# A change to a kernel

A Trainium2 kernel in raw Bass. Each change is traced through the code before it is run; then its result is given, and at the end why.

## The inputs

From the reference program:

~~~python
D_MODEL = 1024
BATCH = 1
SEQ = 256
DEPTH = 2
CHUNK = 64
CONV_CH = 512
CONV_WIDTH = 3
GLA_HEADS = 4
GLA_DK = 64
GLA_DV = 128
GLA_KW = GLA_HEADS * GLA_DK
GLA_VW = GLA_HEADS * GLA_DV
GATE_RANK = 16
GATE_NORMALIZER = 16.0
GATE_LOG_MIN = -1.0
MIX_WIDTH = CONV_CH + GLA_VW
IN_WIDTH = 3 * CONV_CH + 2 * GLA_KW + 2 * GLA_VW + GATE_RANK
IN_SPLITS = (
    CONV_CH,
    2 * CONV_CH,
    3 * CONV_CH,
    3 * CONV_CH + GLA_KW,
    3 * CONV_CH + 2 * GLA_KW,
    3 * CONV_CH + 2 * GLA_KW + GLA_VW,
    3 * CONV_CH + 2 * GLA_KW + 2 * GLA_VW,
)
D_FF = 2816
N_EXPERTS = 8
TOP_K = 2
D_FF_EXPERT = 2816
N_DENSE = (DEPTH + 1) // 2
N_MOE = DEPTH // 2
DEEPNORM_ALPHA = (2.0 * DEPTH) ** 0.25
DEEPNORM_BETA = (8.0 * DEPTH) ** -0.25
LN_EPS = 1e-5
RMS_EPS = 1e-6
N_A = DEPTH // 2
N_B = DEPTH - N_A
PLE_DIM = 256
FOX_HEADS = 16
FOX_HEAD_DIM = D_MODEL // FOX_HEADS
FOX_IN = 3 * D_MODEL + FOX_HEADS
FOX_GATE_BIAS = 3.0
MLA_HEADS = 16
QK_NOPE_DIM = 128
BLOCK_Q = 128
def setup_inputs(seed=0):
    out = dict(first_inputs(seed))
    for name, value in second_inputs(seed + 1).items():
        if name != "x":
            out[name + "_2"] = value
    return out
def setup_inputs(seed=0):
    import zlib
    import numpy as np
    out = dict(_drawn_inputs(seed))
    spreads = {}
    factors = {'gk_b': 8.0,
     'gla_norm_w': 5.828,
     'ple_b_gate_2': 8.0,
     'fox_b_f_2': 44.576,
     'mla_q_norm_2': 8.0,
     'kv_norm_2': 8.0}
    for name, (base, spread) in spreads.items():
        noise = np.random.default_rng([zlib.crc32(name.encode()), seed]).standard_normal(out[name].shape)
        drawn = base * np.exp(spread * noise) if base else spread * noise
        out[name] = __import__('jax').numpy.asarray(drawn.astype(out[name].dtype))
    for name, factor in factors.items():
        out[name] = (out[name] * factor).astype(out[name].dtype)
    return out
~~~

## The kernel

This version passes the check below. Parts that the changes do not touch are left out, as marked.

~~~python
from contextlib import ExitStack
from functools import partial
import numpy as np
import concourse.bass as bass
from concourse import mybir
F32 = mybir.dt.float32
F32R = mybir.dt.float32r
U32 = mybir.dt.uint32
ALU = mybir.AluOpType
ACT = mybir.ActivationFunctionType
AX = mybir.AxisListType
P = 128
# ... lines 13 to 96 left out
for _name, _w in (("ident", P), ("shift1", P), ("shift2", P), ("cross1", P), ("cross2", P), ("cum", P),
# ... lines 98 to 101 left out
NCONST = _col
def constants():
    c = np.zeros((P, NCONST), np.float32)
# ... lines 105 to 109 left out
    put("ident", j == i)
# ... lines 111 to 182 left out
def build(nc, I, out):
# ... lines 184 to 209 left out
    with ExitStack() as ctx:
        def sb(name, cols, dt=F32, rows=P):
            return ctx.enter_context(nc.sbuf_tensor(name, [rows, cols], dt))
        def sem(name):
            return ctx.enter_context(nc.semaphore(name))
# ... lines 215 to 222 left out
        con = sb("con", NCONST)
# ... lines 224 to 286 left out
        def C(name):
            a, b = CONST_COLS[name]
            return con[:, a:b]
        ident, ones = C("ident"), C("ones")
# ... lines 291 to 349 left out
        fgate_lo = split_tensor("fox_gate_lo", KD * FOX_H, arena_at + 4 * (BIG + 15616))
        gt = area(BIG, T, D)
        bgate = area(BIG + 5120, D)
        ptok = area(7168, T, S)
        pT = area(BIG + 3584, 2, S)
        ple_proj = pack[:, 0:2 * D].rearrange("p (k c) -> p k c", k=2)
        pbT = hT[:, :].rearrange("p (i b q) -> p i b q", i=2, b=4)
        hid = hbuf[:, :].rearrange("p (b t f) -> p b t f", b=2, t=T)
        gated = hbuf[:, :].rearrange("p (b c) -> p b c", b=2)
        sgt = sg[:, :].rearrange("p (t f) -> p t f", t=T)
        stats = small[:, 0:24].rearrange("p (t c s) -> p t c s", t=T, c=2)
        mv = small[:, 24:28].rearrange("p (t c) -> p t c", t=T)
        ve = small[:, 28:36].rearrange("p (t h) -> p t h", t=T)
        rstd = small[:, 36:44].rearrange("p (t h) -> p t h", t=T)
        ssq = small[:, 44:52].rearrange("p (t h) -> p t h", t=T)
        dec = small[:, 52:60].rearrange("p (t a c) -> p t a c", t=T, a=2)
        condT = small[:, 60:68]
        one = small[0:1, 68:69]
        c_row = hbuf[0:1, :]
        nmax = small[:, 76:78]
        rsum = small[:, 80:112].rearrange("p (t h) -> p t h", t=T)
        rinv = small[:, 112:144].rearrange("p (t h) -> p t h", t=T)
        mod_cols = small[:, 276:292].rearrange("p (g b) -> p g b", g=4)
        logit = small[:, 144:160].rearrange("p (t e) -> p t e", t=T)
        gate_T = hbuf[0:FOX_H, 0:S]
        logit_T = hbuf[0:EXPERTS, 0:S]
        top8 = small[:, 160:176].rearrange("p (t e) -> p t e", t=T)
        gap = small[:, 176:178]
        fullest = small[:, 272:273]
        e2 = small[:, 178:180]
        w1 = small[:, 180:182]
        w2 = small[:, 182:184]
        idxf = small[:, 184:200].rearrange("p (t e) -> p t e", t=T)
        route = small[:, 200:216].rearrange("p (t e) -> p t e", t=T)
        rtmp = small[:, 216:232].rearrange("p (t e) -> p t e", t=T)
        slotid = rtmp
        slot_w = small[:, 248:250]
        member = small[:, 232:248].rearrange("p (t e) -> p t e", t=T)
        amax = small[:, 256:272].rearrange("p (i h) -> p i h", i=PROBS)
        g_done = sem("g_done")
        g_read = sem("g_read")
        t_done = sem("t_done")
        t_evac = sem("t_evac")
        acc_done = sem("acc_done")
        acc_free = sem("acc_free")
        down_used = sem("down_used")
        act_ready = sem("act_ready")
        dve_ready = sem("dve_ready")
        pool_ready = sem("pool_ready")
        src_ready = sem("src_ready")
        dve_step = sem("dve_step")
        act_step = sem("act_step")
        wide_full = [sem(f"wide_full{i}") for i in range(RW)]
        wide_full2 = [sem(f"wide_full2_{i}") for i in range(RW)]
        down_full = [sem(f"down_full{i}") for i in range(RD)]
        s_con = sem("con_loaded")
        s_x = sem("x_loaded")
        s_c = sem("c_loaded")
        s_rout = sem("router_loaded")
        s_bias = [sem(f"ada_bias_group{group}_loaded") for group in range(3)]
        s_gk = sem("gate_params_loaded")
        rows_out = sem("ada_rows_kept")
        rows_in = sem("ada_rows_spread")
        mini_full = [sem(f"ada_rows_loaded{i}") for i in range(RD)]
        c_turned = sem("c_turned")
        one_ready = sem("one_ready")
        dq_done = sem("mla_queries_down")
        dq_read = sem("mla_queries_down_read")
        s_gla = sem("gla_params_loaded")
        s_low = sem("gla_low_weights_loaded")
        gla_low_hi = sem("gla_low_hi_ready")
        gla_low_lo = sem("gla_low_lo_ready")
        gla_low = sem("gla_low_product")
        gla_low_T = sem("gla_low_read")
        gla_logit = sem("gla_logits")
        gla_log = sem("gla_log_terms_ready")
        gla_gk = sem("gla_gates_ready")
        gla_dec = sem("gla_decay_sums")
        gla_dec_ready = sem("gla_decays_ready")
        gla_cum = sem("gla_running_sums")
        gla_exp = sem("gla_exponentials_ready")
        gla_scaled = sem("gla_q_k_scaled")
        gla_turned = sem("gla_q_k_turned")
        gla_turns = sem("gla_q_k_turns_read")
        gla_scores = sem("gla_scores")
        gla_masked = sem("gla_scores_masked")
        gla_kv = sem("gla_chunk_states")
        gla_state = sem("gla_states_ready")
        gla_out = sem("gla_heads_out")
        gla_squares = sem("gla_squares_summed")
        gla_normed = sem("gla_heads_normed")
        gla_silu = sem("gla_silu_ready")
        gla_y = sem("gla_half_ready")
        gla_z = sem("conv_terms_ready")
        gla_conv = sem("conv_sums")
        gla_conv_read = sem("conv_sums_read")
        s_ln = sem("ln_params_loaded")
        gate_hi_ready = sem("fox_gate_hi_ready")
        gate_lo_ready = sem("fox_gate_lo_ready")
        gate_logits = sem("fox_gate_logits_by_head")
        gate_logits_read = sem("fox_gate_logits_by_head_read")
        gate_done = sem("fox_gate_logits_done")
        gate_cleared = sem("fox_gate_sums_cleared")
        gate_summed = sem("fox_gate_sums_done")
        gate_turned = sem("fox_gate_sums_read")
        gate_low = sem("fox_gate_sums_low_ready")
        kv_done = sem("latent_products_done")
        kv_squared = sem("latent_squares_summed")
        kv_hi_ready = sem("latent_w_hi_ready")
        kv_lo_ready = sem("latent_w_lo_ready")
        kv_read = sem("latent_read")
# ... lines 461 to 563 left out
            at = (slice(None), slice(4 * b, 4 * b + 4), slice(t * P, (t + 1) * P))
            hi, lo = (v[:, :].rearrange("p (k s) -> p k s", s=S)[at] for v in ((uh, ul) if fox else (yh, yl)))
            return hi, lo, A[:, 2 * t + b if fox else b, :].rearrange("p (k s) -> p k s", k=4)
        def flat(ap):
            return {2: lambda a: a, 3: lambda a: a.rearrange("p a b -> p (a b)")}[len(ap.shape)](ap)
        def swiglu(arg):
            if arg == "dense":
                return I["ffn_w_gate"][0], I["ffn_w_up"][0], I["ffn_w_down"][0]
            name, i = arg
            w = I[f"{name}_w_in_2"][i]
            return w[:, 0:FF], w[:, FF:2 * FF], I[f"{name}_w_out_2"][i]
        block = ctx.enter_context(nc.Block())
        @block.sync
        def _(sp):
            released = []
            state_w = {"w": 0}
            def wait_slot(half=1):
                w = state_w["w"]
                if w >= RW:
                    s, v = released[w - RW]
                    if s is lo_ready and half == 0:
                        v -= 2
                    sp.wait_ge(s, v)
            def fill(view_k, kt, cols, freed_by):
                w = state_w["w"]
                dst = wide[w % RW][:, 0:kt * cols].rearrange("p (k c) -> p k c", k=kt)
                cut = (kt + 1) // 2
                wait_slot(0)
                sp.dma_start(dst[:, 0:cut], view_k[:, 0:cut]).then_inc(wide_full[w % RW], 16)
                wait_slot()
                sp.dma_start(dst[:, cut:kt], view_k[:, cut:kt]).then_inc(wide_full2[w % RW], 16)
                released.append(freed_by)
                state_w["w"] = w + 1
            def kview(w_ap):
                return w_ap.rearrange("(k p) c -> p k c", p=P)
            def ada_row(l, group, k):
                return kview(I["ada_w"][l])[:, k, group * ADA_COLS:(group + 1) * ADA_COLS]
            def fill_mini(l, i, group, k, used):
                if used:
                    sp.wait_ge(ada_used, ADA_ROWS * l + used)
                sp.dma_start(down[i % RD][:, :], ada_row(l, group, k)).then_inc(mini_full[i % RD], 16)
            def fill_ada(l):
                for i in range(2):
                    if l:
                        sp.wait_ge(lo_ready, n.lo)
                    fill_mini(l, i, 0, GROUP_0_DOWN[i], 0)
                for h, k in enumerate(GROUP_0_WIDE):
                    w = state_w["w"]
                    wait_slot(h % 2)
                    full = (wide_full, wide_full2)[h % 2]
                    sp.dma_start(wide[w % RW][:, h % 2 * ADA_COLS:(h % 2 + 1) * ADA_COLS], ada_row(l, 0, k)) \
                        .then_inc(full[w % RW], 16)
# ... lines 616 to 625 stand in the diff
                    kview(I["w_out"][l])[:, :, (c - 6) * 512:(c - 5) * 512]
                wait_slot(half)
                rows = slice(4 * half, 4 * half + 4)
                sp.dma_start(wide[w % RW][:, :].rearrange("p (k c) -> p k c", k=KD)[:, rows], v[:, rows]) \
                    .then_inc((wide_full, wide_full2)[half][w % RW], 16)
                if half:
                    released.append((lo_ready, n.lo + 4 * c + 4))
                    state_w["w"] = w + 1
            def load_up(slot, gate, up, at):
                gv = wide[slot][:, :].rearrange("p (k h f) -> p k h f", k=KD, h=2)
                sp.dma_start(gv[:, :, 0], kview(gate)[:, :, bass.ds(at, FU)]).then_inc(wide_full[slot], 16)
                sp.dma_start(gv[:, :, 1], kview(up)[:, :, bass.ds(at, FU)]).then_inc(wide_full2[slot], 16)
            def load_down(dslot, dn, at):
                sp.dma_start(down[dslot][:, :].rearrange("p (f c) -> p f c", f=2),
                             dn[bass.ds(at, FU), :].rearrange("(f p) c -> p f c", p=P)).then_inc(down_full[dslot], 16)
            for index, (kind, arg, n, _) in enumerate(steps):
                behind_moe = index == MOE_AT + 3
                if kind == "ada":
                    fill_ada(arg)
                elif kind == "gla":
                    for what, at, half in MIXER_LOADS:
                        if what == "chunk":
                            mixer_half(arg, at, half, n)
                        else:
                            fill_mini(arg, 4 + at, 1 + at // KD, at % KD, (7, 8)[at] if at < 2 else 7 + at)
                elif kind == "out1" and arg[0] == "w_out":
                    pass
                elif kind in ("out1", "out2"):
                    name, i = arg
                    w_ap = {"w_out": I["w_out"], "fox": I["fox_w_o_2"], "mla": I["mla_w_o_2"]}[name][i]
                    v, kt = kview(w_ap), (KD if kind == "out1" else 2 * KD)
                    cols = WSLOT // kt
                    for c in range(D // cols):
                        fill(v[:, :, c * cols:(c + 1) * cols], kt, cols, (lo_ready, n.lo + 4 * c + 4))
                elif kind == "ffn":
                    gate, up, dn = swiglu(arg)
                    def step_in(j, c):
                        if j >= RW:
                            sp.wait_ge(lo_ready, up_pieces(c - RW, 3) + n.lo)
                        elif j and behind_moe:
                            sp.wait_ge(wide_full2[n.w % RW], NEED_WIDE * (n.w // RW + 1))
                        load_up((n.w + j) % RW, gate, up, c * FU)
                        if j:
                            down_in(j - 1, c - 1)
                    def down_in(j, c):
                        if j >= RD:
                            sp.wait_ge(lo_ready, down_pieces(c - RD, 1, NU) + n.lo)
                        elif n.lo:
                            sp.wait_ge(lo_ready, n.lo)
                            if arg == "dense":
                                sp.wait_ge(ada_used, ADA_ROWS)
                        load_down((n.d + j) % RD, dn, c * FU)
# ... lines 678 to 683 left out
                    with sp.Fori(0, (NU - 3) // 2) as i:
# ... lines 685 to 690 left out
                elif kind == "moe":
                    gates, ups, dns = I["moe_w_gate"][0], I["moe_w_up"][0], I["moe_w_down"][0]
                    sp.wait_ge(ada_used, ADA_ROWS * DEPTH)
                    def load_piece(p, at):
# ... lines 695 to 698 left out
                        sp.wait_ge(lo_ready, n.lo + (before + 1 if before >= 0 else (0 if j >= 4 or what == "down" else -4)))
                        if what == "down":
                            row = u * WCOLS + q * P
                            sp.dma_start(dst, dns[2 * p + e, row:row + P, :]).then_inc(full, 16)
                        elif what == "both":
                            halves = dst.rearrange("p (k h f) -> p k h f", k=2, h=2)
                            for h, part in enumerate((gates, ups)):
                                sp.dma_start(halves[:, :, h], kview(part[2 * p + e])[:, 2 * q:2 * q + 2, u * WCOLS:FF]) \
                                    .then_inc(full, 16)
                        else:
                            part = (gates if what == "gate" else ups)[2 * p + e]
                            sp.dma_start(dst.rearrange("p (k f) -> p k f", k=2),
# ... lines 711 to 723 left out
                elif kind == "kvdown":
                    fill(kview(I["kv_w_down_2"]), KD, KVLORA + ROPE, (kv_lo_ready, 2))
                elif kind == "fox":
                    v = kview(I["fox_w_in_2"][0])
                    for c, at in enumerate(FOX_CHUNKS):
                        fill(v[:, :, at * 512:(at + 1) * 512], KD, 512, (lo_ready, n.lo + 4 * c + 4))
                elif kind == "mla":
                    kv = I["kv_w_up_2"].rearrange("(k p) h d -> p k (h d)", p=P)
                    fill(kv[:, :, 0:2048], 2, 2048, (g_done, n.g + 12))
                    fill(kview(I["mla_w_dq_2"][0]), KD, QLORA, (dq_done, 2))
                    fill(kv[:, :, 2048:4096], 2, 2048, (g_done, n.g + 24))
                    v = I["mla_w_uq_2"][0].rearrange("(k p) h d -> p k (h d)", p=P)
# ... lines 736 to 738 left out
                elif kind == "ple":
                    v = kview(I["ple_w_gate_2"][arg])
                    for c in range(2):
                        fill(v[:, :, c * 512:(c + 1) * 512], KD, 512, (lo_ready, n.lo + 4 * c + 4))
            for t in range(T):
                sp.wait_ge(src_ready, tallies[-1].src - T + t + 1)
                sp.dma_start(out[0, t * P:(t + 1) * P, :], x[:, t, :]).then_inc(s_out, 16)
            sp.wait_ge(s_out, 16 * T)
        @block.tensor
        def _(pe):
# ... lines 749 to 773 left out
            def transposes(tg, blocks):
                open_t(tg)
                for b, block_in in enumerate(blocks):
                    last = nc.tensor.transpose(TB[:, tg % 2, b * P:(b + 1) * P], block_in, ident)
# ... lines 778 to 825 left out
            def keep_clock(count, bank, cols=512):
                for _ in range(count):
                    mm(bank[:, 0:cols], ident, con[:, 0:cols], True, True)
# ... lines 829 to 975 left out
            def run(n, units, walk, past, first_of, last_of, fresh_acc):
# ... lines 977 to 1014 left out
                def turn(j, c):
# ... lines 1016 to 1018 left out
                    for f in range(2):
                        for t in range(T):
                            last = nc.tensor.transpose(TB[:, (n.tg + j) % 2, f * S + t * P:f * S + (t + 1) * P],
                                                       hid[:, 0, t, tok(f)], ident)
# ... lines 1023 to 1032 left out
            def run_dense(n, second_half, latent, late):
# ... lines 1034 to 1134 left out
                def turn(j, c):
# ... lines 1136 to 1138 left out
                    for f in range(2):
                        for t in range(T):
                            last = nc.tensor.transpose(TB[:, (n.tg + j) % 2, f * S + t * P:f * S + (t + 1) * P],
                                                       hid[:, 0, t, tok(f)], ident)
                    last.then_inc(t_done, 1)
                def turn_tile(t):
# ... lines 1145 to 1147 left out
                    for f in range(2):
                        last = nc.tensor.transpose(TB[:, tg % 2, f * S + t * P:f * S + (t + 1) * P], hid[:, 0, t, tok(f)],
                                                   ident)
# ... lines 1151 to 1200 left out
            def run_packed(n):
# ... lines 1202 to 1225 left out
                def turn(p, e, u):
# ... lines 1227 to 1232 left out
                    for f in range(unit_chunks(u)):
                        last = nc.tensor.transpose(TB[:, unit % 2, tok(f)], gated[:, unit % 2, tok(f)], ident)
                    last.then_inc(moe_turned, 1)
                def turn_picks(p):
                    for e in range(2):
                        for t in range(T):
                            last = nc.tensor.transpose(TB[:, 1, tok(2 * e + t)],
                                                       pick[:, t * S + e * P:t * S + e * P + P].bitcast(F32), ident)
# ... lines 1241 to 1336 left out
            def run_all(n, i):
# ... lines 1338 to 1361 left out
                def turn(e, u):
                    pe.wait_ge(moe_product, i * (2 * UNITS) + (e * UNITS + u + 1))
                    for f in range(unit_chunks(u)):
                        for t in range(T):
                            last = nc.tensor.transpose(TB[:, f // 2, (f % 2) * S + t * P:(f % 2) * S + t * P + P],
                                                       gated[:, t, tok(f)], ident)
# ... lines 1368 to 1393 left out
            def turn_x(layer, t, ready):
                if layer:
                    pe.wait_ge(src_ready, ready)
                for k in range(KD):
                    last = nc.tensor.transpose(A[:, 2 * t + k // 4, tok(k % 4)], x[:, t, tok(k)], ident)
                last.then_inc(x_turned, 1)
            def turn_ada_rows(layer):
                pe.wait_ge(ada_rows_ready, 3 * layer + 1)
                for b in range(4):
                    last = nc.tensor.transpose(G[:, 1, tok(b)], ada_rows[:, tok(b)], ident)
# ... lines 1404 to 1415 left out
            for index, (kind, arg, n, before) in enumerate(steps):
                if kind == "ada":
# ... lines 1418 to 1425 left out
                    for k in range(KD):
                        if k == KD - 2 and arg == 0:
                            pe.wait_ge(s_con, 16)
# ... lines 1429 to 1440 left out
                    if plan[index + 1][0] == "mla":
                        pe.wait_ge(t_evac, n.tg)
                        kv_up(n, 0)
                    fill = CLOCK_FILL.get(index, (0, 0, 0))
                    pe.wait_ge(g_read, n.g)
                    for t in range(T):
                        keep_clock(fill[t], G[:, 1, :])
                        pe.wait_ge(src_ready, n.src - T + t + 1)
                        for j in range(2):
                            transposes(n.tg + 2 * t + j, [x[:, t, tok(4 * j + k)] for k in range(4)])
                elif kind == "trs8":
                    pe.wait_ge(t_evac, n.tg)
                    groups = 2
                    view = x if arg == "x" else src
                    first = n.src - (2 if before == "mod" and index in tied else 1)
                    second_half = None
                    fill = CLOCK_FILL.get(index, (0, 0, 0))
                    if before == "gla":
                        layer = plan[index - 1][1]
                        pe.wait_ge(g_read, n.g - 2)
                        keep_clock(fill[0], TB[:, (n.tg + 1) % 2, :])
                        for t in range(T):
                            pe.wait_ge(gla_y, T * layer + t + 1)
                            transposes(n.tg + t, [src[:, t, tok(4 + k)] for k in range(4)])
                        for t in range(T):
                            pe.wait_ge(g_read, n.g - 1 + t)
                            transposes(n.tg + T + t, [src[:, t, tok(k)] for k in range(4)])
                        pe.wait_ge(gla_conv_read, T * (layer + 1))
                        pe.wait_ge(ada_rows_ready, 3 * layer + 3)
                        keep_clock(fill[2], G[:, 1, :])
                        continue
                    spare = G[:, 1, :]
                    behind_ple = plan[index - 2][0] == "ple"
                    if n.g:
                        pe.wait_ge(g_read, n.g - behind_ple)
                    if late_half(index):
                        ple = plan[index + 1]
                        if ple[0] == "ple":
                            pe.wait_ge(s_ple, 48 * (ple[1] + 1))
                            for k in range(2):
                                for t in range(T):
                                    last = nc.tensor.transpose(G[:, 1, tok(2 * k + t)], ptok[:, t, tok(k)], ident)
                            last.then_inc(ple_turned, 1)
                        half_turn(n.tg, 0, first, view, fill[0], 0 if ple[0] == "ple" else 1, n.g if behind_ple else 0)
                        keep_clock(fill[2], G[:, 1, :])
                        second_half = partial(half_turn, n.tg, 1, n.src, view, fill[1])
                        continue
                    for t in range(T):
                        keep_clock(fill[t], spare)
                        pe.wait_ge(src_ready, n.src if t else first)
                        for j in range(groups):
                            transposes(n.tg + groups * t + j, [view[:, t, tok(4 * j + k)] for k in range(4)])
# ... lines 1493 to 1498 stand in the diff
                            if k % 2 == 0:
                                pe.wait_ge(mod_low, 4 * arg + k // 2 + 1)
                            cols = slice(k * RANK, (k + 1) * RANK)
                            last = mm3(G[0:RANK, 0, 0:S], low_hi[:, cols], low_lo[:, cols], uhv[:, k, :], ulv[:, k, :],
                                       k == 0, k == KD - 1)
                        last.then_inc(gla_low, 1)
                    def logits():
                        pe.wait_ge(s_gk, 32 * (arg + 1))
                        pe.wait_ge(gla_low_T, arg + 1)
                        for t in range(T):
                            o = A[:, 1, t * KW:(t + 1) * KW]
                            mm(o, ones[0:1, :], gkb[0:1, :], True, False)
                            last = mm(o, glowT[0:RANK, tok(t)], gkw2[0:RANK, :], False, True)
                        last.then_inc(gla_logit, 1)
                    def decay_sums():
                        pe.wait_ge(gla_gk, arg + 1)
                        for t in range(T):
                            for a in range(2):
                                last = mm(A[:, 0, t * 4 + a * 2:t * 4 + a * 2 + 2], gk[:, t, tok(a)], C("chunks"), True, True)
                        last.then_inc(gla_dec, 1)
                    def running_sums(t):
                        if t:
                            pe.wait_ge(gla_dec_ready, arg + 1)
                        bank = A[:, 1 - t, :]
                        mm(bank[:, 0:KW], C("cum"), gk[:, t, :], True, True)
                        mm(bank[:, KW:2 * KW], C("suffix"), gk[:, t, :], True, True).then_inc(gla_cum, 1)
                    def turn_q_k():
                        pe.wait_ge(gla_scaled, T * (arg + 1))
                        for bank in range(2):
                            for j in range(2 * T):
                                a, t = divmod(j, T)
                                block = kinv[:, t, tok(a)] if bank else proj[:, t, C_Q + a * P:C_Q + (a + 1) * P]
                                last = nc.tensor.transpose(A[:, bank, tok(j)], block, ident)
                            last.then_inc(gla_turned, 1)
                    def scores():
                        pe.wait_ge(gla_turns, 2 * (arg + 1))
                        for f in range(2):
                            r = slice(DK * f, DK * f + DK)
                            for j in range(2 * T):
                                a, t = divmod(j, T)
                                last = mm(A[:, f, tok(j)], gkT[r, a, tok(t)], gqT[r, a, tok(t)], True, True)
                            last.then_inc(gla_scores, 1)
                    def chunk_state(c):
                        if c < 2:
                            pe.wait_ge(g_read, n.g + 4)
                            pe.wait_ge(gla_masked, 2 * arg + c + 1)
                        else:
                            pe.wait_ge(gla_state, 2 * arg + 1)
                        t, r = c // 2, slice(CHUNK * (c % 2), CHUNK * (c % 2) + CHUNK)
                        for a in range(2):
                            last = mm(A[:, c % 2, a * KW:(a + 1) * KW], proj[r, t, C_K + a * P:C_K + (a + 1) * P],
                                      proj[r, t, C_V + a * KW:C_V + (a + 1) * KW], True, True)
# ... lines 1551 to 1629 left out
                elif kind == "router":
# ... lines 1631 to 1639 left out
                    for t in range(T):
                        last = nc.tensor.transpose(G[:, (n.g + 1) % 2, t * EXPERTS:(t + 1) * EXPERTS], logit_T[:, tok(t)],
                                                   ident[0:EXPERTS, 0:EXPERTS])
# ... lines 1643 to 1660 left out
                elif kind == "fox":
                    def gate_products(c, q):
# ... lines 1663 to 1671 left out
                        if (c, q) == (2, 0):
                            pe.wait_ge(gate_logits_read, 1)
                            for t in range(T):
                                o = A[:, t, 0:FOX_H]
                                mm(o, ones[0:1, :], bfrow[0:1, :], True, False)
                                mm(o, gate_T[:, tok(t)], ident[0:FOX_H, 0:FOX_H], False, True).then_inc(gate_done, 1)
# ... lines 1678 to 1738 left out
        def _(act):
            act.dma_start(c_row, I["c"]).then_inc(s_c, 16)
            act.dma_start(x, I["x"][0].rearrange("(t p) c -> p t c", p=P)).then_inc(s_x, 16)
# ... lines 1742 to 2210 left out
        def _(pool):
            def bc(row):
                return row.partition_broadcast(P)
            def load_ln(s):
                if s < 2 * DEPTH:
                    name = ("ln1", "ln2")[s % 2]
                    rows = I[f"{name}_g"][s // 2], I[f"{name}_b"][s // 2]
                elif s < 6 * DEPTH:
                    i, j = divmod(s - 2 * DEPTH, 4)
                    rows = I["ln_g_2"][i, j], I["ln_b_2"][i, j]
                else:
                    return
                for half, row in enumerate(rows):
                    pool.dma_start(lnp[:, half * D:(half + 1) * D], bc(row)).then_inc(s_ln, 16)
            def load_gla(l):
                pool.dma_start(convw, bc(I["conv_w"][l])).then_inc(s_gla, 16)
                pool.dma_start(gnw, bc(I["gla_norm_w"][l])).then_inc(s_gla, 16)
            def load_gk(l):
                pool.dma_start(gkw2[0:RANK, :], I["gk_w2"][l]).then_inc(s_gk, 16)
                pool.dma_start(gkb[0:1, :], I["gk_b"][l:l + 1]).then_inc(s_gk, 16)
            def load_bias(l, group):
                for j in range(4):
                    at = group * ADA_COLS + j * 512
                    pool.dma_start(mod[32 * j:32 * j + 32, 2 * group, 0:512],
                                   I["ada_b"][l, at:at + 512].partition_broadcast(32)).then_inc(s_bias[group], 16)
            def spread_rows(l, group):
                pool.wait_ge(ada_rows_ready, 3 * l + group + 1)
                kept = ada_kept[2 * l + group - 1]
                pool.dma_start(kept.rearrange("(j c) -> j c", j=4), ada_rows[0:P:32, :]).then_inc(rows_out, 16)
                pool.wait_ge(rows_out, 16 * (2 * l + group))
                for half in range(2):
                    pool.dma_start(mod[:, 2 * group + half, :], bc(kept[half * D:(half + 1) * D])).then_inc(rows_in, 16)
            def load_ple(i):
                pool.dma_start(bgate, bc(I["ple_b_gate_2"][i])).then_inc(s_ple, 16)
                pool.dma_start(ple_proj, I["ple_w_proj_2"][i].rearrange("(k p) c -> p k c", p=P)).then_inc(s_ple, 16)
                pool.dma_start(ptok, I["p_2"][i, 0].rearrange("(t p) c -> p t c", p=P)).then_inc(s_ple, 16)
            def root(dve, width):
                a = CONST_COLS["minushalf"][0]
                for t in range(T):
                    pool.wait_ge(dve_ready, dve + t + 1)
                    nc.gpsimd.tensor_tensor(rstd[:, t, 0:width], ve[:, t, 0:width], con[:, a:a + width],
                                            ALU.pow).then_inc(pool_ready, 1)
            def load_low(l):
                pool.dma_start(low_raw.rearrange("p (k r) -> p k r", k=KD),
                               I["w_in"][l].rearrange("(k p) c -> p k c", p=P)[:, :, C_LOW:C_LOW + RANK]).then_inc(s_low, 16)
            load_bias(0, 0)
            load_low(0)
            load_gk(0)
            pool.wait_ge(ada_used, KD)
            for group in (1, 2):
                load_bias(0, group)
            load_gla(0)
# ... lines 2263 to 2269 stand in the diff
                    root(n.dve, HEADS)
                    spread_rows(arg, 2)
                elif kind in ("kvdown", "mla"):
                    root(n.dve, 1)
                elif kind == "ln":
                    folded = (woven(index) or 0) == index + 2
                    root(n.dve, 1)
                    pool.wait_ge(src_ready, n.src + (4 if folded else 2))
                    if folded:
                        pool.wait_ge(x_ready, T * (n.ln // 2 + 1))
                    load_ln(n.ln + 1)
                    if n.ln == 0:
                        load_bias(1, 0)
                    if n.ln == 1:
                        load_low(1)
                        load_gk(1)
                        load_gla(1)
                        for group in (1, 2):
                            load_bias(1, group)
                    if n.ln == 2 * DEPTH - 1:
                        pool.dma_start(qnw, bc(I["mla_q_norm_2"][0])).then_inc(s_attn, 16)
                        pool.dma_start(kvnw, bc(I["kv_norm_2"])).then_inc(s_attn, 16)
                        pool.dma_start(bfrow[0:1, :], I["fox_b_f_2"]).then_inc(s_attn, 16)
                        pool.dma_start(fgate_raw.rearrange("p (k h) -> p k h", k=KD),
                                       I["fox_w_in_2"][0].rearrange("(k p) c -> p k c", p=P)[:, :, 3 * D:3 * D + FOX_H]) \
                            .then_inc(s_attn, 16)
                    if n.ln >= 2 * DEPTH and n.ln % 4 == 1:
                        load_ple((n.ln - 2 * DEPTH) // 4)
        @block.vector
        def _(dve):
            V = nc.vector
            step = [0]
            def link(ins):
                step[0] += 1
                ins.then_inc(dve_step, 1)
                dve.wait_ge(dve_step, step[0])
            def copy_out(g, dst, cols, scale=None):
                dve.wait_ge(g_done, g + 1)
                if scale is None:
                    V.tensor_copy(flat(dst), G[:, g % 2, 0:cols]).then_inc(g_read, 1)
                else:
                    V.tensor_scalar(dst, G[:, g % 2, 0:cols], scale, None, ALU.mult).then_inc(g_read, 1)
            def log_sigmoid(g, scratch, cols, a):
                dve.wait_ge(act_ready, a)
                V.scalar_tensor_tensor(out=scratch, in0=G[:, g % 2, 0:cols], scalar=0.0, in1=scratch,
                                       op0=ALU.min, op1=ALU.subtract).then_inc(g_read, 1)
                dve.wait_ge(g_read, g + 1)
            def mean_eps(t, width, size, a):
                dve.wait_ge(act_ready, a)
                V.tensor_scalar(ve[:, t, 0:width], ssq[:, t, 0:width], 1.0 / size, RMS_EPS,
                                ALU.mult, ALU.add).then_inc(dve_ready, 1)
            def rope(dst, lo, hi, cos, sin, t1):
# ... lines 2322 to 2328 left out
            def attention(n, m, g0, tg0, max0, act0, fox):
                banks = bank_filled(FOX_D if fox else VH)
                mask = con[:, CONST_COLS["open"][0]:CONST_COLS["causal"][1]]
# ... lines 2332 to 2775 left out
                    lower_half("trs8", trs, 1, 2)
                    dve.wait_ge(acc_done, n.acc)
                if before == "moe":
                    add(1)
                if before == "ple":
                    dve.wait_ge(acc_done, n.acc)
                residual(arg, n, before, 1)
                V.tensor_copy(nmax[0:1, 0:1], mv[0:1, 0, 0:1]).then_inc(acc_free, 1)
                if not by_tile:
                    lower_half("trs8", trs, 0, 2)
                    lower_half("trs8", trs, 1, 2)
                moments(arg, 1)
                if row is None:
                    normalize(n, 1)
                else:
                    folded(n, 1, row)
                if by_tile:
                    early_rest(behind, 1)
                if before == "ple":
                    early_rest(behind, 0)
                    early_rest(behind, 1)
                lower_half("trs8", trs, 2, 2)
                lower_half("trs8", trs, 3, 2)
                dve.wait_ge(src_ready, n.src + 2 * step)
            def latent(n):
                def latent_mean_eps(t):
                    dve.wait_ge(kv_squared, t + 1)
                    V.tensor_scalar(ve[:, t, 0:1], ssq[:, t, 0:1], 1.0 / KVLORA, RMS_EPS, ALU.mult, ALU.add) \
                        .then_inc(dve_ready, 1)
                dve.wait_ge(s_attn, 64)
                for t in range(T):
                    latent_mean_eps(t)
                half = ROPE // 2
                for t in range(T):
                    cos = C("cos").rearrange("p (t c) -> p t c", t=T)[:, t, :]
                    sin = C("sin").rearrange("p (t c) -> p t c", t=T)[:, t, :]
                    link(rope((krd[:, t, 0:half], krd[:, t, half:ROPE]), A[:, t, KVLORA:KVLORA + half],
                              A[:, t, KVLORA + half:KVLORA + ROPE], cos, sin, rinv[:, :, :].rearrange("p a b -> p (a b)")))
                    link(V.tensor_copy(krd[:, t, ROPE:2 * ROPE], krd[:, t, 0:ROPE]))
                    dve.wait_ge(pool_ready, n.pool + t + 1)
                    V.scalar_tensor_tensor(out=ckv[:, t, :], in0=A[:, t, 0:KVLORA], scalar=rstd[:, t, 0:1], in1=kvnw,
                                           op0=ALU.mult, op1=ALU.mult).then_inc(kv_read, 1)
                dve.wait_ge(kv_read, T)
                V.tensor_copy(nmax[0:1, 0:1], rstd[0:1, 0, 0:1]).then_inc(dve_ready, 1)
            for index, (kind, arg, n, before) in enumerate(steps):
                if kind == "start":
                    V.memset(one, 1.0).then_inc(one_ready, 1)
                elif kind == "ada":
                    dve.wait_ge(gla_low_hi, arg + 1)
                    V.tensor_tensor(low_lo[:, :], low_raw, low_hi[:, :].bitcast(F32), ALU.subtract).then_inc(gla_low_lo, 1)
                    sum_rows(arg, 0, G[:, 0, :])
                    if arg == 0:
                        dve.wait_ge(s_con, 16)
# ... lines 2829 to 2834 stand in the diff
                    def gates():
                        dve.wait_ge(gla_log, arg + 1)
                        terms = lsg.rearrange("p t c -> p (t c)")
                        link(V.scalar_tensor_tensor(out=terms, in0=A[:, 1, :], scalar=0.0, in1=terms,
                                                    op0=ALU.min, op1=ALU.subtract))
                        V.tensor_scalar(gk.rearrange("p t c -> p (t c)"), terms, 1.0 / 16.0, -1.0, ALU.mult, ALU.max) \
                            .then_inc(gla_gk, 1)
                    def scaled(t):
                        dve.wait_ge(g_read, n.g + t + 1)
                        dve.wait_ge(gla_exp, T * arg + t + 1)
                        q, k = proj[:, t, C_Q:C_Q + KW], proj[:, t, C_K:C_K + KW]
                        V.scalar_tensor_tensor(out=q, in0=q, scalar=DK ** -0.5, in1=e3[:, t, 0:KW],
                                               op0=ALU.mult, op1=ALU.mult)
                        link(V.tensor_tensor(kinv[:, t, :], k, e3[:, t, 2 * KW:3 * KW], ALU.mult))
                        V.tensor_tensor(k, k, e3[:, t, KW:2 * KW], ALU.mult).then_inc(gla_scaled, 1)
                    def masked(f):
                        dve.wait_ge(gla_scores, 2 * arg + f + 1)
                        V.tensor_tensor(stm[:, f], A[:, f, :].rearrange("p (h i) -> p h i", h=HEADS),
                                        C("cum").unsqueeze(1).to_broadcast([P, HEADS, P]), ALU.mult).then_inc(gla_masked, 1)
                    def states(c):
                        dve.wait_ge(gla_kv, 3 * arg + c + 1)
                        dve.wait_ge(gla_dec_ready, arg + 1)
                        for f in range(2):
                            r = slice(DK * f, DK * f + DK)
                            for a in range(2):
                                kv = A[r, c % 2, a * KW + f * DV:a * KW + (f + 1) * DV]
                                if c == 0:
                                    last = V.tensor_copy(state[r, 0, a, f * DV:(f + 1) * DV], kv)
                                else:
                                    last = V.scalar_tensor_tensor(out=state[r, c, a, f * DV:(f + 1) * DV],
                                                                  in0=state[r, c - 1, a, f * DV:(f + 1) * DV],
                                                                  scalar=dec[r, c // 2, a, c % 2:c % 2 + 1], in1=kv,
                                                                  op0=ALU.mult, op1=ALU.add)
                        return last
                    def mean_square(t):
                        dve.wait_ge(gla_squares, T * arg + t + 1)
                        V.tensor_scalar(ve[:, t, 0:HEADS], ssq[:, t, 0:HEADS], 1.0 / DV, RMS_EPS,
                                        ALU.mult, ALU.add).then_inc(dve_ready, 1)
                    def normed(t):
                        dve.wait_ge(pool_ready, n.pool + t + 1)
                        y = src[:, t, CONV:CONV + VW]
                        for h in range(HEADS):
                            last = V.scalar_tensor_tensor(out=y[:, h * DV:(h + 1) * DV], in0=A[:, 1 - t, h * DV:(h + 1) * DV],
                                                          scalar=rstd[:, t, h:h + 1], in1=gnw, op0=ALU.mult, op1=ALU.mult)
                        last.then_inc(gla_normed, 1)
                    def conv_terms(t, which):
                        zc = proj[:, t, C_C:C_C + CONV]
                        if which == 0:
                            dve.wait_ge(g_read, n.g + 6 + t + 1)
                            V.tensor_tensor(proj[:, t, C_H:C_H + CONV], zc, convw[:, 0, :], ALU.mult)
                        if which == 1:
                            V.tensor_tensor(z1[:, t, :], zc, convw[:, 1, :], ALU.mult)
# ... lines 2887 to 3044 left out
                elif kind == "fox":
# ... lines 3046 to 3076 left out
                    V.tensor_tensor(part_of[:, :], ident[:, 0:FOX_H], ident[:, LOW_ROWS:LOW_ROWS + FOX_H], ALU.add)
# ... lines 3078 to 3126 left out
def kernel(**inputs):
# ... lines 3128 to 3131 left out
    for name in NAMES:
        a = np.ascontiguousarray(inputs[name])
        arrays[f"in_{name}"] = a
        aps[name] = nc.dram_tensor(f"in_{name}", a.shape, mybir.dt.from_np(a.dtype), kind="ExternalInput").ap()
    arrays["in_con"] = constants()
    aps["con"] = nc.dram_tensor("in_con", (P, NCONST), F32, kind="ExternalInput").ap()
# ... lines 3138 to 3141 left out
~~~

## The check

Each version is built for the chip and then run in the instruction-level simulator with its race detector on. The run must end, and the outputs must be finite and agree with the reference within bounds. A version can fail by a data race, a semaphore race, a deadlock, NaN or inf, wrong values, a read of memory that it has not written, or a refusal by the build. The simulator fills memory that was never written with NaN and refuses most reads of bytes that still belong to an earlier tile.

## Change 1, to the kernel above

~~~diff
--- before.py
+++ after.py
@@ -616,10 +616,10 @@
                     if h % 2:
                         released.append((ada_used, ADA_ROWS * l + k + 1))
                         state_w["w"] = w + 1
-                if l == 0:
-                    sp.dma_start(con[:, :], I["con"]).then_inc(s_con, 16)
+                sp.dma_start(ident, I["con"][:, 0:P]).then_inc(s_con, 16)
                 for i in range(2, 4):
                     fill_mini(l, i, 0, GROUP_0_DOWN[i], i - 1)
+                sp.dma_start(con[:, P:NCONST], I["con"][:, P:NCONST]).then_inc(s_con, 16)
             def mixer_half(l, c, half, n):
                 w = state_w["w"]
                 v = kview(I["w_in"][l])[:, :, GLA_CHUNKS[c] * 512:(GLA_CHUNKS[c] + 1) * 512] if c < 6 else \
@@ -1493,6 +1493,8 @@
                     keep_clock(fill[2], spare)
                 elif kind == "gla":
                     pe.wait_ge(t_evac, n.tg)
+                    if arg == 0:
+                        pe.wait_ge(s_con, 32)
                     def low_product():
                         pe.wait_ge(gla_low_lo, arg + 1)
                         for k in range(KD):
@@ -2263,7 +2265,7 @@
             load_ln(0)
             pool.dma_start(routw[:, :].rearrange("p (k e) -> p k e", k=KD),
                            I["router_w"][0].rearrange("(k p) e -> p k e", p=P)).then_inc(s_rout, 16)
-            pool.wait_ge(s_con, 16)
+            pool.wait_ge(s_con, 32)
             for index, (kind, arg, n, _) in enumerate(steps):
                 if kind == "gla":
                     spread_rows(arg, 1)
@@ -2829,6 +2831,8 @@
                         dve.wait_ge(s_x, 16)
                 elif kind == "modT":
                     modulate_turned(arg)
+                    if arg == 0:
+                        dve.wait_ge(s_con, 32)
                     early_rest(index, 0)
                     early_rest(index, 1)
                 elif kind == "gla":
~~~

### Trace

1. Hunks in order:
- `fill_ada`: the guarded load of `con[:, :]` becomes two loads, `ident` (columns 0 to 127) and `con[:, P:NCONST]`, each adding 16 to `s_con`. The `if l == 0:` goes away, and two `fill_mini` calls stand between the loads.
- Tensor queue, "gla": `s_con` 32 is awaited for arg 0, after `t_evac`.
- Pool: its wait before the step loop goes from 16 to 32.
- Vector, "modT": `s_con` 32 is awaited for arg 0, after `modulate_turned`.

2. Are the shapes and columns right? "ident" is the first name in the constants loop with width P, and both DMAs name equal column ranges on the two sides. Together they cover 0..NCONST without overlap, assuming `_col` starts at 0 on an omitted line. The operands are SBUF and DRAM on the SP queue, which is legal.

3. Layer 0 on SP, by hand. The two minis i=0,1 go out with `used` 0. Then come the wide rows, the `ident` load, and `fill_mini(0, 2, 0, ..., 1)`, which waits `ada_used >= 1`. `fill_mini(0, 3, 0, ..., 2)` waits `ada_used >= 2`, and the rest of `con` follows. Does anything make SP wait for `ident` to land before the second load is issued? The only waits between are on `ada_used`, at values 1 and 2. The tensor queue first asks for `s_con` at `if k == KD - 2 and arg == 0`, that is k = 6 of 8. So `ada_used` 1 and 2 concern early rows that do not need the constants, and no printed line awaits `s_con` on SP. Both loads can be in flight together.

4. Who still waits for 16? The tensor queue keeps `pe.wait_ge(s_con, 16)` at k = 6, and the vector queue keeps `dve.wait_ge(s_con, 16)` under "ada" for arg 0. Each is meant to say that `ident` has landed. Could the second load's increments help reach 16? The Trainium skill on DMA says that participating engines each add their own 1 when their data lands, that completion is not FIFO per issuing queue, and that two in-flight DMAs sharing a semaphore can meet a threshold with a mixture. With 128 partitions on each side, each load spreads over 16 engines. For example, 10 increments from `ident` and 6 from the rest give 16 while some partitions of `ident` are missing. Issue order on SP does not close this. By contrast, the passing code gives a wide slot's two halves separate semaphores, `wide_full` and `wide_full2`, and had one load on `s_con`. The wait for 16 is thus one that different increments can meet.

5. The waits for 32: at layer 0 the total is exactly 32, so a wait for 32 means both loads landed, provided no third load runs. Pool's wait stands before its step loop, and it has already passed `ada_used` KD. Tensor and vector take theirs in layer 0. Those values are sound for layer 0.

6. Does layer 1 repeat the loads? The loop calls `fill_ada(arg)` for each "ada" step, and `if l:` inside shows l = 1 occurs. With the guard gone, `ident` and the remaining columns are written again, taking `s_con` to 64. Before the l = 1 writes, SP waits on `lo_ready`, slot releases and `ada_used` values, while no printed wait asks for 48 or 64. The tensor transposes with `ident` in `turn_x(1, 0, ...)` are not ordered behind the new write, though the bytes are the same. That is an overlapping write and read of `con`, a second fault and a data race, later in the run.

7. Is any column above 127 read before a wait for 32? `keep_clock` reads `con[:, 0:512]`, and whether it can precede the "gla" wait is not shown. Its count comes from `CLOCK_FILL`, whose contents are left out, as are the scalar queue's waits and much of "ada". No finding rests on this.

8. Deadlock? Pool's wait for 32 needs the second load, which needs `ada_used` 2. That increment comes from early rows, before the k = 6 wait, and Pool gives its biases for group 0 earlier. No cycle shows in the printed lines.

9. Ranking: the wait for 16 on a semaphore now fed by two unordered loads is met in the first "ada" step. The unguarded reload races with readers of `con` only at layer 1. The forecast is a semaphore race on `s_con`, with a data race on `ident` as the nearest alternative.

Verdict before the run: it fails with a semaphore race (chance of passing: 4 in 100).

### Result

The version failed with a semaphore race.

~~~text
SemaphoreRace: PE (I-1907) waits for semaphore $119 con_loaded >= 16, which can be met by SP (I-100) (incremented it to 16) and also by SP (I-105) (incremented it to 32): on hardware the wait may pass after either.
~~~

## Trying a fix

Step 4 found this: PE (I-1907) is the k = 6 wait on `con_loaded`, I-100 the `ident` load, I-105 the rest. The rest must be issued only once `ident` counts 16, needing no new semaphore. Step 6's unguarded reload needs `if l == 0:` back.

~~~diff
--- before.py
+++ after.py
@@ -617,8 +617,11 @@
                         released.append((ada_used, ADA_ROWS * l + k + 1))
                         state_w["w"] = w + 1
-                sp.dma_start(ident, I["con"][:, 0:P]).then_inc(s_con, 16)
+                if l == 0:
+                    sp.dma_start(ident, I["con"][:, 0:P]).then_inc(s_con, 16)
                 for i in range(2, 4):
                     fill_mini(l, i, 0, GROUP_0_DOWN[i], i - 1)
-                sp.dma_start(con[:, P:NCONST], I["con"][:, P:NCONST]).then_inc(s_con, 16)
+                if l == 0:
+                    sp.wait_ge(s_con, 16)
+                    sp.dma_start(con[:, P:NCONST], I["con"][:, P:NCONST]).then_inc(s_con, 16)
             def mixer_half(l, c, half, n):
                 w = state_w["w"]
~~~

The second load's increments now follow the first load's sixteen, so a wait for 16 can only mean `ident`, and 32 is the final total. SP's new wait depends only on a load already issued, so no cycle arises. The remaining risk is a reader of columns above 127 on a left-out line before a wait for 32, such as a `keep_clock` call in "ada" or "modT". The printed waits make a pass the likelier outcome. Chance of passing: 77 in 100.

The patched version passed the check.

The pass bears out the order of the two loads, though not on a chip, where the patched version was not run. The patch cures the fault and gives up the overlap of the two loads; the SP queue also issues nothing after the new wait until `ident` has landed. "must be issued only once `ident` counts 16" is too strong: a semaphore per load would also do. Neither the new wait nor the restored guard was tested alone, but the message names the second load of layer 0, which the guard leaves in place. The check reported no unordered read of columns above 127, though the lines that may read them early are left out.

## Why change 1 failed

The rule is the message's: a wait must not be one that different increments can meet. An increment that the wait did not count is safe when it is ordered after the wait or after the increments counted. Before the change, one load behind `if l == 0:` was the single source of the 16.

A chip could meet this fault. The Trainium skill's DMA page says that a mixture of engine completions can pass the wait while part of the first load is stale.

The trace in hindsight. The forecast was right, and steps 3 and 4 decided it: two unordered loads, one wait for 16. The result bears out step 3, since the message shows both increments able to meet the wait. The reload race of step 6 was not reported by the run, so it stays unproven; the patched version does not have it, because `if l == 0:` guards both loads and the count ends at 32. Steps 2, 3, 7 and 8 lean partly on left-out lines: the start of `_col`, the row order in "ada", `CLOCK_FILL`, and unseen waits.

To carry over. When one DMA is split in two on the same semaphore, find every old wait for 16 and check that the second load is issued only after the first has landed, or only after that wait has passed; otherwise the wait must count both loads, or each load needs its own semaphore. Check too that a run-once guard around the old load still covers both new ones.
